# A change to a kernel

A Trainium2 kernel in raw Bass. Each change is traced through the code before it is run; then its result is given, and at the end why.

## The inputs

From the reference program:

~~~python
D_MODEL = 1024
BATCH = 1
SEQ = 512
DEPTH = 2
GRID_W = 64
CTX_LEN = 256
Q_BLOCK = 128
EPS = 1e-6
ROPE_BASE = 10000.0
H_A = 8
Q_LORA = 384
KV_LORA = 256
NOPE_A = 64
ROPE_A = 32
V_A = 64
H_B = 4
DH_B = 64
V_B = 2 * DH_B
D_FF = 2816
CONV_W = 3
QKV_B = H_B * 2 * DH_B
IN_W = Q_LORA + KV_LORA + ROPE_A + 3 * QKV_B + 2 * D_MODEL
A_HEADS = 8
HEAD_DIM = 64
A_WIDTH = A_HEADS * HEAD_DIM
IDX_HEADS = 4
IDX_DIM = 64
TOPK_MAX = 256
ATTN_SCALE = HEAD_DIM ** -0.5
IDX_SCALE = (IDX_DIM ** -0.5) * (IDX_HEADS ** -0.5)
ROPE_THETA = 500000.0
ROT_DIM = HEAD_DIM // 4
B_HEADS = 4
B_DK = 32
B_DV = 64
B_KWIDTH = B_HEADS * B_DK
B_VWIDTH = B_HEADS * B_DV
GATE_RANK = 16
GATE_TAU = 16.0
CHUNK = 64
POOL_WINDOWS = (2, 4, 8, 16)
C_GROUPS = 4
C_GROUP_DIM = 64
C_WIDTH = C_GROUPS * C_GROUP_DIM
MIX_WIDTH = A_WIDTH + B_VWIDTH + C_WIDTH
IN_WIDTH = sum(SPLIT_SIZES)
CONV_WIDTH = 3
_drawn_inputs = setup_inputs
def setup_inputs(seed=0):
    out = dict(first_inputs(seed))
    for name, value in second_inputs(seed + 1).items():
        if name != "x":
            out[name + "_2"] = value
    return out
def setup_inputs(seed=0):
    import zlib
    import numpy as np
    out = dict(_drawn_inputs(seed))
    spreads = {}
    factors = {'g_mix': 5.568,
     'g_ffn': 3.047,
     'g_q': 8.0,
     'g_kv': 8.0,
     'lam_q1': 4.593,
     'lam_k1': 4.801,
     'lam_q2': 4.577,
     'lam_k2': 5.167,
     'g_sub': 4.843,
     'conv_b': 4.653,
     'b_gate_2': 8.0,
     'gla_norm_g_2': 5.886,
     'norm2_g_2': 2.749,
     'conv_b_2': 6.677,
     'final_norm_g_2': 2.842}
    for name, (base, spread) in spreads.items():
        noise = np.random.default_rng([zlib.crc32(name.encode()), seed]).standard_normal(out[name].shape)
        drawn = base * np.exp(spread * noise) if base else spread * noise
        out[name] = __import__('jax').numpy.asarray(drawn.astype(out[name].dtype))
    for name, factor in factors.items():
        out[name] = (out[name] * factor).astype(out[name].dtype)
    return out
~~~

## The kernel

This version passes the check below. Parts that the changes do not touch are left out, as marked.

~~~python
import math
import numpy as np
import concourse.bass as bass
import concourse.mybir as mybir
from concourse.alu_op_type import AluOpType as ALU
P = 128
D = 1024
DC = D // P
CTX, SEQ = 256, 512
TOK = CTX + SEQ
LAYERS = 2
EPS = 1e-6
H_A, NOPE, ROPE_A, V_A = 8, 64, 32, 64
QK_A = NOPE + ROPE_A
Q_LORA, KV_LORA = 384, 256
H_B, DH_B = 4, 64
# ... lines 17 to 31 left out
QT = SEQ // P
# ... lines 33 to 40 left out
BANK = 512
# ... lines 42 to 94 left out
class Count:
    def __init__(self, n=0):
        self.n, self.i, self.per = n, None, 0
    def add(self, k=1):
        self.n += k
        return self
    def now(self, back=0, times=1):
        v = (self.n - back) * times
        return v if self.i is None else self.i * (self.per * times) + v
    def enter(self, i, per):
        self.i, self.per, self.start = i, per, self.n
    def leave(self, turns):
        assert self.n == self.start + self.per, (self.n, self.start, self.per)
        self.i, self.n = None, self.start + self.per * turns
# ... lines 109 to 118 left out
        for c, _ in self.counts:
# ... lines 120 to 136 left out
def lora_events(l):
# ... lines 138 to 142 left out
    events += [("norm", "spread", None), ("rot", ("dq", 1), None)] + tile_of(("dq", 3), G) + [("rot", ("dq", 2), None)]
    return events
QUERY_SCALE = {"qn": QK_A ** -0.5, "qr": QK_A ** -0.5, "dq": DH_B ** -0.5}
Q_TILES = [("qr", 0), ("qr", 1)] + [("qn", m) for m in range(4)]
def up_events(l):
    G = groups_of(l)
    after = {("qr", 0): ("dq", 3), ("qr", 1): ("qr", 0), ("qn", 0): ("qr", 1)}
# ... lines 150 to 158 left out
def rot_place(l, name, k):
    return 0 if l == 0 and name[0] == "dk" else k % 2
def odd(step):
    _, c, nk = step
    return nk == CTX and c == P
def share_of(l, i, step, two):
    if two and odd(step):
# ... lines 166 to 168 left out
    return (0.25, 0.75) if step[2] == TOK else (0.2, 0.6)
def laid_out(units, l, two):
    steps = steps_of(l)
    share = [part for i, step in enumerate(steps) for part in share_of(l, i, step, two)]
    bounds = [sum(share[:i + 1]) for i in range(len(share))]
    pieces = []
    for kind, name, g in units:
        if kind == "rot":
            pieces.append((2.5, (kind, name, g, DC - 1)))
        else:
            pieces += [(g[1] / CTX, (kind, name, g, k)) for k in range(DC)]
    total, done, at = sum(w for w, _ in pieces), 0.0, 0
    slots = [[] for _ in share]
    for w, piece in pieces:
# ... lines 183 to 188 left out
    return [slots[2 * i:2 * i + 2] for i in range(len(steps))]
def key_fills(l):
    units = []
    for m in range(H_B):
        units += tile_of(("dk", m), BOTH)
        if m:
            units.insert(len(units) - 1, ("rot", ("dk", m - 1), None))
    return laid_out(units + [("rot", ("dk", H_B - 1), None)], l, True)
def gate_fills(l):
    return laid_out([e for m in range(DC) for e in tile_of(("ga", m), groups_of(l))], l, False)
# ... lines 199 to 219 left out
IN2_AT = [LAYERS * (MIX_SLABS + OUT_SLABS) + BOTH_SLABS + FFN_SLABS + l * (IN2_SLABS + OUT_SLABS + FFN_SLABS)
          for l in range(LAYERS)]
# ... lines 222 to 238 left out
def build(nc, wstream, ada_w, c_in, params, x_in, rope_tab, pos_in, cnt_in, ada_first, c_cols, out):
    from contextlib import ExitStack
    ctx = ExitStack()
    with ctx:
# ... lines 243 to 256 left out
        mod = sb("mod", [P, LAYERS, MODS, 2])
        gain = sb("gain", [P, 2, DC, 2])
        lam_p = sb("lam_p", [P, LAYERS, 2])
        lam_e = sb("lam_e", [P, LAYERS, 2])
        neg_lam = sb("neg_lam", [P, LAYERS])
# ... lines 262 to 268 left out
        def ph(name, kb, shape, dt=F32):
            return sb(name, shape, dt, at=PH + int(kb * KB))
        FW = 48 + -(-2 * HALF * WIDE * 4 // 32) * 32 / KB
        def over_x(name, kb, shape, dt=F32):
            return sb(name, shape, dt, at=X_AT + int(kb * KB))
        ada_c = [ph("ada_c0", 112, [P, DC, C_ROWS]), over_x("ada_c1", 12, [P, ADA_VECTORS[1], D]),
                 ph("ada_c2", FW, [P, ADA_VECTORS[2], D]), ph("ada_c3", 135.75, [P, ADA_VECTORS[3], D])]
        ada_c.append(ada_c[3])
        ada_t = [[ph(f"ada_t{i}{j}", a + 4 * j, [P, D]) for j in range(ADA_SLOTS[i])]
                 for i, a in enumerate((8, 135, FW + 4, 143.75, 8))]
        first_w = [ph(f"first_w{b}", a, [P, DC, FIRST_COLS]) for b, a in enumerate((0, 72, 16, 88))]
        first_rows = [ph(f"first_rows{b}", 104 + 2 * b, [P, FIRST_COLS]) for b in range(len(first_w))]
        ada_o = ph("ada_o", 143, [P, D])
        h_hl = ph("h_hl", 0, [P, 2, DC, TOK], F32R)
        spare = {n: ph(f"spare{n}", kb, [P, 2, SLAB], F32R) for n, kb in SPARE.items()}
        def split_of(n):
# ... lines 285 to 290 stand in the diff
        kn = [ph(f"kn{l}", a, [P, H_A // 2, TOK]) for l, a in enumerate((78, 68))]
        vA = [ph(f"vA{l}", a, [P, TOK // P, H_A * V_A]) for l, a in enumerate((90, 80))]
# ... lines 293 to 298 stand in the diff
              [None, [ph(f"pT11{a}", 139 + 3 * a, [P, TOK]) for a in range(2)]]]
        pT_b = [pT[0][0][0], ph("pTb1", 60, [P, TOK])]
        ropeB = [ph(f"ropeB{l}", a, [P, 2, SEQ]) for l, a in enumerate((123, 131))]
        rot = [[ph(f"rot{l}{i}", a + 2 * i, [P, SEQ]) for i in range(2)] for l, a in enumerate((127, 135))]
        qr_far = [[[ph("qr_far000", 129, [P, CTX]), ph("qr_far001", 130, [P, CTX])],
                   [ph("qr_far010", 134, [P, CTX]), over_x("qr_far011", 23, [P, CTX])]],
                  [[over_x(f"qr_far10{i}", 18 + 3 * i, [P, CTX]) for i in range(2)],
                   [ph(f"qr_far11{i}", 145 + i, [P, CTX]) for i in range(2)]]]
        ropeA = [ph(f"ropeA{l}", a, [P, 2, SEQ]) for l, a in enumerate((131, 139))]
        cq = [ph(f"cq{l}", a, [P, 3, SEQS[l]]) for l, a in enumerate((60, 56))]
        ckv = [ph(f"ckv{l}", a, [P, 2, TOK]) for l, a in enumerate((69, 62))]
        cq_hl = [ph(f"cq_hl{l}", a, [P, 2, 3, SEQS[l]], F32R) for l, a in enumerate((105, 95))]
        ckv_hl = [over_x("ckv_hl0", 0, [P, 2, 2, TOK], F32R), ph("ckv_hl1", 107, [P, 2, 2, TOK], F32R)]
        sumL, sqL, unL = ([[ph(f"{n}{l}{i}", a + o + 3 * i, [P, TOK]) for i in range(2)] for l, a in enumerate((78, 68))]
                          for n, o in (("sumL", 0), ("sqL", 6), ("unL", 12)))
        ga = [ph(f"ga{l}", a, [P, DC, SEQS[l]]) for l, a in enumerate((78, 64))]
        def chunks(name, l, places):
            return [[ph(f"{name}{l}{i}{k}", places[4 * i + k], [P, SEQS[l]], F32R) for k in range(4)] for i in range(2)]
# ... lines 317 to 320 left out
        sumB = [[ph(f"sumB{l}{i}", a + w * i, [P, SEQS[l]]) for i in range(H_B)] for l, a, w in ((0, 105, 3), (1, 119, 2))]
        unB = [[ph(f"unB{l}{i}", a + w * i, [P, SEQS[l]]) for i in range(2)] for l, a, w in ((0, 60, 3), (1, 131, 2))]
        gate_b = [[ph(f"gate_b{l}{i}", a + w * i, [P, SEQS[l]]) for i in range(2)] for l, a, w in ((0, 138, 3), (1, 135, 2))]
        y_a, y_b = ([[ph(f"{n}{l}{i}", at[l][i], [P, SEQS[l]]) for i in range(2)] for l in range(LAYERS)]
                    for n, at in (("y_a", ((144, 51), (139, 141))), ("y_b", ((48, 54), (143, 145)))))
        m_hl = [ph(f"m_hl{l}", 0, [P, 2, DC, SEQS[l]], F32R) for l in range(LAYERS)]
# ... lines 327 to 339 left out
        uaw, ubw = ([ph(f"{n}{i}", FW + (2 * i + j) * 3.0625, [P, WIDE + 2]) for i in range(2)]
                    for j, n in enumerate(("uaw", "ubw")))
        caw, cbw, saw = (ph(n, FW + 12.25 + 3.03125 * j, [P, WIDE]) for j, n in enumerate(("caw", "cbw", "saw")))
# ... lines 343 to 363 left out
        far = ph("far", 86, [P, QT, SEQ])
        score = ph("score", 94, [P, SEQ])
        work = ph("work", 96, [P, SEQ])
        relu = [[ph(f"relu{j}{i}", a + 2 * i, [P, SEQ]) for i in range(IDX_HEADS)] for j, a in enumerate((98, 112))]
# ... lines 368 to 370 left out
        att_off_t = [ph(f"att_off{i}", a, [P, 6 * P]) for i, a in enumerate((94, 122, 138, 99))]
        att_diag = [ph(f"att_diag{i}", a, [P, SEQ]) for i, a in enumerate((97, 125, 141, 127))]
# ... lines 373 to 385 left out
        mix_hl = [ph(f"mix_hl{k}", a, [P, 2, SEQ], F32R) for k, a in enumerate((78, 82, 122, 126, 56, 66, 62, 74))]
        ps = ctx.enter_context(nc.psum_tensor("ps", [P, 8, BANK], F32))
        def col(name, j=0, w=1, rows=slice(0, P)):
# ... lines 389 to 402 left out
        def sem(name):
            return ctx.enter_context(nc.semaphore(name))
# ... lines 405 to 407 left out
        split_done = sem("split_done")
# ... lines 409 to 429 left out
        full_ready = sem("full_ready")
        hi_ready = sem("hi_ready")
        hl_ready = sem("hl_ready")
        v_step = sem("v_step")
        a_step = sem("a_step")
        x_loaded = sem("x_loaded")
# ... lines 436 to 441 stand in the diff
        merge_done = sem("merge_done")
        gate_ready = sem("gate_ready")
        s_ready = sem("s_ready")
        s_max = sem("s_max")
        p_ready = sem("p_ready")
        p_normed = sem("p_normed")
# ... lines 448 to 478 left out
        def _(sp):
# ... lines 480 to 482 left out
            def reload(turn, s):
                sp.wait_ge(split_done, turn * RAW_SLOTS + (s + 1 - RAW_SLOTS))
# ... lines 485 to 558 left out
        def _(pe):
            slab, res, sq, hl = Count(), Count(), Count(), Count()
            items, outs, norms, added = Count(), Count(), Count(), Count()
            def open_slab():
                slab.add()
                pe.wait_ge(split_done, slab.now())
# ... lines 565 to 633 left out
            def lambdas():
                pe.wait_ge(loaded, 16)
                pe.wait_ge(v_lam, LAYERS)
# ... lines 637 to 729 left out
            def mla(l):
# ... lines 731 to 744 left out
                def step(what):
# ... lines 746 to 766 left out
                project_after(up_events(l), weight, act, perm, src, {("dq", 3): dq3})
                rots.add(3)
# ... lines 769 to 785 left out
            def own_tokens(l, groups):
                return [(g[0] - (TOK - SEQS[l]), g[1]) for g in groups]
            def from_first(t, l):
                def of(k, g):
                    c = g[0] - (TOK - SEQS[l])
# ... lines 791 to 797 left out
            def attend2(l, two, scores, values, fills):
                steps = steps_of(l)
                n, maps = len(steps), 2 if two else 1
                start = res.n
                pe.wait_ge(acc_taken, start - (0 if two else 2))
                def transpose(i, a):
                    nk = steps[i][2]
                    pe.wait_ge(p_normed, normed.now() + maps * i + a + 1)
                    if maps * i + a:
                        pe.wait_ge(t_taken, items.now() + maps * i + a)
                    else:
                        pe.wait_ge(acc_taken, start)
                    transpose_tiles(prob[l][i % 2][:, a, :], nk).then_inc(t_ready, 1)
                def value(i):
                    pe.wait_ge(t_taken, items.now() + maps * (i + 1))
                    if outs.n + i:
                        pe.wait_ge(o_taken, outs.now() + i)
                    values(steps[i], i % 2, 6).then_inc(o_ready, 1)
                def next_scores(i):
                    if i + 1 < n:
                        ended = i if odd(steps[i + 1]) else i + 1
                        if exped.n + ended:
                            pe.wait_ge(p_ready, exped.now() + 2 * ended)
                        scores(steps[i + 1])
                scores(steps[0])
                for i in range(n):
                    fills(i, 0)
                    next_scores(i)
                    if two:
                        transpose(i, 0)
                        fills(i, 1)
                        if i >= 1:
                            value(i - 1)
                        transpose(i, 1)
                    else:
                        fills(i, 1)
                        transpose(i, 0)
                        if i >= 1:
                            value(i - 1)
                value(n - 1)
                items.add(maps * n)
                normed.add(maps * n)
                exped.add(2 * n)
                outs.add(n)
# ... lines 842 to 846 left out
            def pieces(nk):
                return [(a, c, min(BANK, nk - c)) for c in range(0, nk, BANK) for a in range(2)]
# ... lines 849 to 852 left out
            def filler(l, fills):
                perm, src = ropes_of(l)
                at = {}
                def fill(i, part):
                    for kind, name, g, k in fills[i][part]:
                        if kind == "rot":
                            rotate(perm(name), src(name), at[name], bank=NORM_BANK)
                            rots.add()
# ... lines 861 to 870 left out
            def attn_a(l):
                wait_rot()
                def scores(step):
                    j, c, nk = step
                    c -= TOK - SEQS[l]
                    for a, k0, n in pieces(nk):
                        r = slice(NOPE * a, NOPE * a + NOPE)
                        nc.tensor.matmul(ps[:, 2 * a + k0 // BANK + odd(step), 0:n], qn[l][r, j, c:c + P], kn[l][r, j, k0:k0 + n],
                                         start=True, stop=False)
                    for a, k0, n in pieces(nk):
                        h = 2 * j + a
                        row = ROPE_A * (h % 4)
                        if k0 == 0 or step == steps_of(1)[0] and l == 1:
                            r = slice(row, row + ROPE_A)
                            queries = qr[l][r, h // 4, c:c + P]
                        else:
# ... lines 887 to 889 left out
                            r = slice((row + P // 2) % P, (row + P // 2) % P + ROPE_A)
                            t = (step[1] - CTX) // P
                            queries = qr_far[l][h // 4][t // 2][r, (t % 2) * P:(t % 2 + 1) * P]
                        mm = nc.tensor.matmul(ps[:, 2 * a + k0 // BANK + odd(step), 0:n], queries,
                                              kr[l][r, k0:k0 + n], start=False, stop=True, tile_position=(r.start, 0))
                    mm.then_inc(s_ready, 1)
                def values(step, slot, bank):
                    j, c, nk = step
# ... lines 898 to 900 left out
                            mm = nc.tensor.matmul(ps[V_A * a:V_A * (a + 1), bank, 0:P], vA[l][:, t, h * V_A:(h + 1) * V_A],
                                                  turned(l, True, slot, a, t), start=t == 0, stop=t == nk // P - 1)
                    return mm
                attend2(l, True, scores, values, filler(l, key_fills(l)))
            def attn_b(l):
                wait_rot()
# ... lines 907 to 916 stand in the diff
                    for t in range(nk // P):
                        mm = nc.tensor.matmul(ps[:, bank, 0:P], vB[l][:, t, h * P:(h + 1) * P], turned(l, False, slot, 0, t),
                                              start=t == 0, stop=t == nk // P - 1)
                    return mm
# ... lines 921 to 927 stand in the diff
                pe.wait_ge(acc_taken, res.now())
                per = DC // slabs
                for s in range(slabs):
                    w = open_slab()
                    for j, tok in enumerate(tokens):
                        for k in range(per):
# ... lines 934 to 941 left out
            def mixed(l):
                G = groups_of(l)
                first = TOK - SEQS[l]
# ... lines 945 to 962 left out
                per = SEQS[l] // P
                tiles = H_B * per
                norms.add()
                sq.add(H_B)
                w = open_slab()
                for g in G:
                    o = open_acc(g[1])
                    for k in range(DC):
# ... lines 971 to 973 left out
                        elif g == G[-1] and k >= DC - H_B:
                            head = k - (DC - H_B)
                            if head == 0:
                                pe.wait_ge(var_ready, norms.now(back=1))
                            pe.wait_ge(sq_ready, sq.now(back=H_B - 1 - head))
                            sums_of(head, 0, per)
                pe.wait_ge(sq_ready, sq.now())
                sums_of(H_B - 1, 0, per).then_inc(sums_ready, 1)
# ... lines 982 to 1003 left out
            def chunk_sums(sums, tiles, adds, first=0):
# ... lines 1005 to 1008 left out
                for n, t in enumerate(tiles):
# ... lines 1010 to 1012 left out
            def keep_busy(times, bank=IDLE_BANK):
                for _ in range(times):
                    nc.tensor.matmul(ps[:, bank, :], col("ident", 0, P), par[:, 0:BANK], start=True, stop=True)
# ... lines 1016 to 1114 left out
            def index_logits(t, h):
# ... lines 1116 to 1118 left out
                pe.wait_ge(rot_done, rots.now() + INDEX_ROTS)
# ... lines 1120 to 1252 left out
        def _(act):
            res, acc, slab, sq, full = Count(), Count(), Count(), Count(), Count()
            norms, squared, rots, items, outs = (Count() for _ in range(5))
            merges, steps, idx, spreads = (Count() for _ in range(4))
            cut, passed = Count(), set()
            copy = ACT.Copy
# ... lines 1259 to 1271 left out
            def split_high():
# ... lines 1273 to 1281 left out
                nc.scalar.activation(split_of(n)[:, 0, :], raw[:, n % RAW_SLOTS, :], copy).then_inc(hi_split, 1)
            def pass_slab():
                slab.add()
                act.wait_ge(slab_used, slab.now())
                split_high()
            def step(ins):
                steps.add()
                ins.then_inc(a_step, 1)
                act.wait_ge(a_step, steps.now())
# ... lines 1291 to 1316 left out
            def raise_chunk(m, gains, double=False):
# ... lines 1318 to 1322 left out
                for i in range(2 if double else 1):
# ... lines 1324 to 1329 left out
                    if double and i == 0:
                        step(nc.scalar.activation(xm, xm, ACT.Identity, scale=col("g_final", m)))
                        nc.scalar.activation(h2[:, 0, m, :], xm, ACT.Identity, scale=gains(m)).then_inc(hi_ready, 1)
            def take_spread(*dsts):
                spreads.add()
                act.wait_ge(raised_spread, spreads.now())
                for i, dst in enumerate(dsts):
                    ins = nc.scalar.activation(dst[:, :], ps[:, ACC_BANKS + i, :], copy)
                ins.then_inc(rs_ready, 1)
            def highs(chunks, src, dst, groups, shift=None):
                for k in range(chunks):
                    full.add()
                    act.wait_ge(full_ready, full.now())
                    for g in groups:
                        c = slice(g[0], g[0] + g[1])
                        if shift is None:
                            ins = nc.scalar.activation(dst(k)[:, c], src(k)[:, c], copy)
# ... lines 1347 to 1349 left out
            def span(groups):
                return slice(groups[0][0], groups[-1][0] + groups[-1][1])
# ... lines 1352 to 1355 left out
            def block_rows(b):
                summed.add()
                act.wait_ge(block_summed, summed.now())
                nc.scalar.activation(first_rows[b][:, :], ps[:, FIRST_BANKS[b], :], copy).then_inc(rows_ready, 1)
            summed = Count()
            def lambdas():
                bring(lam_e[:, :, :].rearrange("p l j -> p (l j)"), take(2 * LAYERS, False), ACT.Exp)
            def settle(l, kind, name, g, bank=None):
                first = TOK - SEQS[l]
                if kind == "rot":
                    o = take(SEQ, False, bank)
                    k = rots.n
                    rots.add()
                    if l == 0 and name[0] == "dk":
# ... lines 1370 to 1373 left out
                else:
# ... lines 1375 to 1377 left out
                    own, both = slice(g[0] - first, g[0] - first + g[1]), slice(g[0], g[0] + g[1])
                    if kind == "kr":
                        d = kr[l][:, both]
                    elif kind in ("ckv", "kn", "dk"):
                        d = {"ckv": ckv, "kn": kn, "dk": dk}[kind][l][:, m, both]
                    else:
                        d = {"cq": cq, "dq": dq, "qr": qr, "qn": qn, "ga": ga}[kind][l][:, m, own]
# ... lines 1385 to 1388 left out
            def mla(l):
                G = groups_of(l)
                first = TOK - SEQS[l]
# ... lines 1392 to 1404 left out
                for k0 in range(0, DC, 4):
                    if l == 0 and k0:
                        block_rows(1)
                        block_rows(3)
                    highs(4, lambda k: unN[k % 2], lambda k: h_hl[:, 0, k0 + k, :], BOTH,
                          lambda k, g: mod[:, l, k0 + k, which(g)])
                for n, (kind, name, g) in enumerate(lora_events(l)):
# ... lines 1412 to 1415 left out
                    elif name == "squares":
                        squares(lambda k: cq[l][:, k, :], 3, [(0, SEQS[l])], sumL[l][0], sqL[l])
                        squares(lambda k: ckv[l][:, k, :], 2, BOTH, sumL[l][1], sqL[l])
                    elif name == "sums":
                        roots((SEQS[l] + TOK) // P)
                    else:
                        highs(3, lambda k: unL[l][k % 2], lambda k: cq_hl[l][:, 0, k, :], [(0, SEQS[l])])
# ... lines 1423 to 1428 left out
            def attend2(l, two, fills):
                steps = steps_of(l)
                maps = 2 if two else 1
                def exps(i):
                    if i == len(steps):
                        return
                    nk, st = steps[i][2], stat[:, i % 2, :]
                    for a in range(2):
                        act.wait_ge(s_max, maxed.now() + 2 * i + a + 1)
                        nc.scalar.activation(prob[l][i % 2][:, a, 0:nk], banks(2 * a + odd(steps[i]), nk), ACT.Exp, bias=st[:, a:a + 1],
                                             scale=-1.0, accum_out=st[:, 2 + a:3 + a]).then_inc(p_ready, 1)
                def taken(i, a):
                    nk = steps[i][2]
                    act.wait_ge(t_ready, items.now() + maps * i + a + 1)
                    if i >= 2:
                        act.wait_ge(o_ready, outs.now() + i - 1)
                    if l == 0:
                        d, o = (pT[l][i % 2][a] if two else pT_b[i % 2])[:, 0:nk], banks(4, nk)
                    elif i % 2:
                        d, o = pT[l][1][a][:, 0:nk], banks(4, nk)
                    else:
                        d, o = x[:, 3 * a:3 * a + 3, 0:CTX], banks(4, nk).rearrange("p (c n) -> p c n", n=CTX)
                    nc.scalar.activation(d, o, copy).then_inc(t_taken, 1)
                def fill(i, part):
                    for kind, name, g, k in fills[i][part]:
                        if k == DC - 1:
                            settle(l, kind, name, g, bank=NORM_BANK)
                exps(0)
                for i in range(len(steps)):
                    fill(i, 0)
                    if two:
                        taken(i, 0)
                        fill(i, 1)
                        exps(i + 1)
                        taken(i, 1)
                    else:
# ... lines 1465 to 1470 stand in the diff
            maxed = Count()
            def attn_a(l):
                attend2(l, True, key_fills(l))
                act.wait_ge(o_taken, outs.now())
# ... lines 1475 to 1485 stand in the diff
                for _ in range(slabs - 1):
                    pass_slab()
                for t in range(n):
                    o, last = take(width, t == n - 1, bank=t), t == n - 1
                    if scale is None:
                        bring(dst(t), o, closes=last)
                    else:
                        bring(dst(t), o, ACT.Identity, closes=last, scale=scale(t))
            def mixed(l):
                G = groups_of(l)
                first = TOK - SEQS[l]
                own = lambda g: slice(g[0] - first, g[0] - first + g[1])
# ... lines 1498 to 1500 left out
                for h in range(H_B):
                    squares(lambda k: dq[l][:, h, :], 1, [(0, SEQS[l])], sumB[l][h], None)
# ... lines 1503 to 1517 left out
                roots(H_B * SEQS[l] // P)
                gate(1)
                highs(2, lambda k: unB[l][k], lambda k: oB_hl[l][0][k][:, :], [(0, SEQS[l])])
                branch_a(0)
                highs(2, lambda k: unB[l][k], lambda k: oB_hl[l][0][2 + k][:, :], [(0, SEQS[l])])
# ... lines 1523 to 1535 left out
                for m in range(DC):
                    if m < DC - 1:
                        pass_slab()
# ... lines 1539 to 1544 left out
            def merged_high(l, k):
                act.wait_ge(merge_done, merges.now() + k + 1)
                nc.scalar.activation(m_hl[l][:, 0, k, :], ga[l][:, k, :], copy).then_inc(hi_ready, 1)
            def which(g):
                return slice(0, 1) if g[0] == CTX else slice(1, 2)
# ... lines 1550 to 1563 left out
            def gated(m, n):
# ... lines 1565 to 1567 left out
                nc.scalar.activation(g_hl[:, 0, m, 0:n], cb[:, 0:n], copy).then_inc(hi_ready, 1)
            def ffn2(l):
                for m in range(FC):
                    full.add()
                    convs.add()
                    pass_slab()
                    if m == 0:
                        roots(QT)
                    pass_slab()
# ... lines 1577 to 1580 left out
                if l < LAYERS - 1:
# ... lines 1582 to 1584 left out
            def down(gains, turns, double=False):
                if turns:
                    act.dma_start(pos[:, :], pos_in).then_inc(rope_in, 16)
                for m in range(DC):
                    for _ in range(3):
                        pass_slab()
# ... lines 1591 to 1596 left out
            angs = Count()
            def ffn_both(l):
# ... lines 1599 to 1601 left out
                def tile(m, j):
# ... lines 1603 to 1612 left out
                    nc.scalar.activation(gw_hl[:, 0, m, :], cbw[:, :], copy).then_inc(hi_ready, 1)
                for half in range(2):
# ... lines 1615 to 1620 left out
                    for m in range(DC):
                        for t in range(m * HALF, (m + 1) * HALF):
                            if t % SLAB_TILES == SLAB_TILES - 1 and t < DC * HALF - 1:
                                pass_slab()
# ... lines 1625 to 1637 left out
            def in2(l):
# ... lines 1639 to 1659 left out
                def projections(events, j, beside=None):
                    for kind, name, g in events:
# ... lines 1662 to 1672 left out
                        else:
                            o = take(SEQ, False)
                            if j >= 2:
                                act.wait_ge(rot_done, rots.now() + j - 1)
# ... lines 1677 to 1715 left out
            def mix_high(k):
                nc.scalar.activation(mix_hl[k][:, 0, :], mix[:, k, :], copy).then_inc(hi_ready, 1)
# ... lines 1718 to 1733 left out
            def dsa(l):
# ... lines 1735 to 1751 left out
                for i in range(n):
# ... lines 1753 to 1756 left out
                    nc.scalar.activation(pT2[i % 2][:, :, 0:nk], ps[:, 4:6, 0:nk], copy).then_inc(t_taken, 1)
# ... lines 1758 to 1792 left out
        def _(dve):
# ... lines 1794 to 1796 left out
            rots, spreads, scored, exped = (Count() for _ in range(4))
            cut, passed = Count(), set()
            def split_low(k=1):
                for _ in range(k):
                    n = cut.n
                    if passes_over(n, passed):
                        continue
                    cut.add()
                    if n >= N_SLABS:
                        return
                    if any(n in slabs for slabs in POOL_SLABS):
                        continue
                    if any(n == slabs.stop for slabs in POOL_SLABS):
                        dve.wait_ge(split_done, n)
                    if n == ADA_AHEAD:
                        ada_tiles(1, sum(ADA_AFTER[j] for j in ADA_AFTER if j < n), ADA_AFTER[n])
                    dve.wait_ge(hi_split, n + 1)
                    nc.vector.tensor_tensor(split_of(n)[:, 1, :], raw[:, n % RAW_SLOTS, :],
                                            split_of(n)[:, 0, :].bitcast(F32), ALU.subtract).then_inc(split_done, 1)
                    if n in ADA_AFTER and n != ADA_AHEAD:
                        if n == min(ADA_AFTER):
                            dve.wait_ge(c_ready, 2)
                        ada_tiles(1, sum(ADA_AFTER[j] for j in ADA_AFTER if j < n), ADA_AFTER[n])
                        if n == max(ADA_AFTER):
                            add_bias(1)
# ... lines 1822 to 1870 left out
            def low(src, dst, shift=None):
                dve.wait_ge(hi_ready, his.add().now())
                if shift is None:
                    ins = nc.vector.tensor_tensor(dst[1], src, dst[0].bitcast(F32), ALU.subtract)
                else:
                    for c, value in shift:
                        ins = nc.vector.scalar_tensor_tensor(dst[1][:, c], src[:, c], value, dst[0][:, c].bitcast(F32),
# ... lines 1878 to 1882 left out
            def scale_rows(segs, un):
                at, j, last = 0, 0, None
                for K, groups, _, src, gains, shift, dst in segs:
                    c = span(groups)
                    for k in range(K):
# ... lines 1888 to 1890 left out
                        for g in groups:
                            cg = slice(g[0], g[0] + g[1])
                            ins = nc.vector.scalar_tensor_tensor(u[:, cg], src(k, cg), gains(k, g),
# ... lines 1894 to 1917 left out
            def raised_low(m, gains, sums):
                if gains is not None:
                    dve.wait_ge(hi_ready, his.add().now())
                    nc.vector.scalar_tensor_tensor(h2[:, 1, m, :], x[:, m, CTX:TOK], gains(m), h2[:, 0, m, :].bitcast(F32),
                                                   ALU.mult, ALU.subtract).then_inc(hl_ready, 1)
# ... lines 1923 to 1954 left out
            def lat_col(g):
                return slice(0, 1) if g[0] == CTX else slice(1, 2)
# ... lines 1957 to 1983 left out
            def start():
                nc.vector.memset(mod[:, LAYERS - 1, :, :], 0.0)
                dve.wait_ge(loaded, 16)
                for l in range(LAYERS):
# ... lines 1988 to 1991 left out
                for l in range(LAYERS):
                    v(nc.vector.scalar_tensor_tensor(neg_lam[:, l:l + 1], lam_e[:, l, 1:2], -lam_init(l), lam_e[:, l, 0:1],
                                                     ALU.add, ALU.subtract))
# ... lines 1995 to 2017 left out
            def own_span(l):
                return [(0, SEQS[l])]
# ... lines 2020 to 2024 left out
            def turn(l, name):
                kind, m = name
                k = rots.n
                rots.add()
                if kind == "kr":
                    dst, tab = kr[l][:, CTX:TOK], ropeA[l]
                elif kind == "qr":
                    dst, tab = qr[l][:, m, SEQS[l] - SEQ:], ropeA[l]
                elif kind == "dq":
                    dst, tab = dq[l][:, m, SEQS[l] - SEQ:], ropeB[l]
                else:
                    dst, tab = dk[l][:, m, CTX:TOK], ropeB[l]
                dve.wait_ge(acc_taken, res.now())
                rope(dst, rot[l][rot_place(l, name, k)][:, :], tab[:, 0, :], tab[:, 1, :]).then_inc(rot_done, 1)
            def settle(l, kind, name, g):
# ... lines 2040 to 2042 left out
                elif closes_slab(name, g):
                    split_low()
            def mla(l):
                def seg(k0, n):
                    return (n, BOTH, D, lambda k, c: x[:, k0 + k, c], lambda k, g: gain[:, 0, k0 + k, lat_col(g)],
                            lambda k, g: mod[:, l, k0 + k, lat_col(g)],
                            lambda k, c: (h_hl[:, 0, k0 + k, c], h_hl[:, 1, k0 + k, c]))
                if l == 0:
                    add_squares([(DC, BOTH, D)], sumN, sqN)
                    split_low(SPLIT_SLOTS)
# ... lines 2053 to 2077 left out
                split_low()
                res.add(TOK // P)
            def far_queries(l):
                for m in range(2):
                    for i in range(2):
                        c = SEQS[l] - SEQ + i * CTX
                        for row in (0, P // 2):
# ... lines 2085 to 2091 stand in the diff
                    dve.wait_ge(s_ready, scored.now() + i + 1)
                    for a in range(2):
                        nc.vector.tensor_reduce(st[:, a:a + 1], banks(2 * a + odd(steps[i]), steps[i][2]), AX.X, ALU.min)\
                            .then_inc(s_max, 1)
                def out_tile(i):
                    dve.wait_ge(o_ready, outs.now() + i + 1)
                    output(steps[i], 6).then_inc(o_taken, 1)
                def fill(i):
                    for part in fills[i]:
                        for kind, name, g, k in part:
                            if k == DC - 1:
                                settle(l, kind, name, g)
                maxima(0)
                if far and l == 1:
                    far_queries(l)
                for i in range(len(steps)):
                    dve.wait_ge(p_ready, exped.now() + 2 * (i + 1))
                    normalise(steps[i], stat[:, i % 2, :], prob[l][i % 2])
                    if i + 1 < len(steps):
                        maxima(i + 1)
                    if far and l == 0 and i == 0:
                        far_queries(l)
# ... lines 2114 to 2119 stand in the diff
                exped.add(2 * len(steps))
                outs.add(len(steps))
            def attn_a(l):
                def normalise(step, st, p):
                    nk = step[2]
                    v(nc.vector.reciprocal(st[:, 4:6], st[:, 2:4]))
# ... lines 2126 to 2128 left out
                def output(step, bank):
                    j, c, _ = step
                    c -= TOK - SEQS[l]
                    return nc.vector.tensor_copy(qn[l][:, j, c:c + P], ps[:, bank, 0:P])
                attend2(l, normalise, output, key_fills(l), True)
                for k in range(4):
# ... lines 2135 to 2141 stand in the diff
                    nk = step[2]
                    v(nc.vector.reciprocal(st[:, 4:6], st[:, 2:4]))
                    v(nc.vector.tensor_scalar(st[:, 5:6], st[:, 5:6], neg_lam[:, l:l + 1], None, ALU.mult))
                    v(nc.vector.tensor_scalar(p[:, 0, 0:nk], p[:, 0, 0:nk], st[:, 4:5], None, ALU.mult))
                    nc.vector.scalar_tensor_tensor(p[:, 0, 0:nk], p[:, 1, 0:nk], st[:, 5:6], p[:, 0, 0:nk], ALU.mult, ALU.add)\
                        .then_inc(p_normed, 1)
                def output(step, bank):
# ... lines 2149 to 2155 stand in the diff
                def head(h):
                    return (1, own_span(l), 2 * DH_B, lambda k, c: dq[l][:, h, c], lambda k, g: gsub[:, :], None,
                            lambda k, c: (oB_hl[l][0][h][:, c], oB_hl[l][1][h][:, c]))
                heads_b = [head(h) for h in range(H_B)]
                brief = [seg[0:3] for seg in heads_b]
                merged = Count()
                def gate():
                    split_low()
# ... lines 2164 to 2166 left out
                def branch_b():
                    split_low()
# ... lines 2169 to 2208 left out
                for m in range(DC):
                    for g in G:
                        closes = g == G[-1]
                        take_residual(m, g, mod[:, l, 2 * DC + m, lat_col(g)], OUT1_AT[l] + m if closes else None)
                        if closes and m < DC - 1:
                            split_low()
                        add_part(m, g, sumN[0], sqN, TOK - SEQS[l])
                    if m == DC - 2:
                        split_low()
# ... lines 2218 to 2223 left out
            def ffn(l, n):
# ... lines 2225 to 2229 left out
                for m in range(FC):
                    j = m % 2
                    split_low()
# ... lines 2233 to 2235 left out
                    split_low()
# ... lines 2237 to 2252 left out
            def take_residual(m, g, gate, slab):
                res.add()
                if slab is None:
                    dve.wait_ge(part_ready, parts.add().now())
# ... lines 2257 to 2259 left out
                if gate is None:
                    ins = nc.vector.tensor_tensor(xm, xm, o, ALU.add)
                else:
                    ins = nc.vector.scalar_tensor_tensor(xm, o, gate, xm, ALU.mult, ALU.add)
                ins.then_inc(acc_taken, 1)
                dve.wait_ge(acc_taken, res.now())
            def ffn2(l):
# ... lines 2267 to 2269 left out
                for m in range(FC):
# ... lines 2271 to 2273 left out
                    split_low()
# ... lines 2275 to 2279 left out
                    split_low()
                    take_scaled(ub[j][:, 0:SEQ], FFN2_AT[l] + 2 * m + 1, rs_up[:, :])
                    gated(m, ub[j][:, 0:SEQ])
                last = l == LAYERS - 1
                down(DOWN2_AT[l], None, None if last else (lambda m: col(f"norm1{l + 1}", m)), 1, not last)
            def down(first, l, gains, sums, turns):
                for m in range(DC):
                    split_low(2)
                    take_residual(m, LAT[0], None if l is None else mod[:, l, 5 * DC + m, 0:1], first + 3 * m + 2)
                    split_low()
# ... lines 2290 to 2292 left out
            copied, parts = Count(), Count()
# ... lines 2294 to 2423 left out
            def best_keys():
                tril, above = col("tril", 0, P), col("above", 0, P)
                v(nc.vector.tensor_scalar(far[:, 0, 0:P], above, -1.0, None, ALU.mult))
                for t in range(1, QT):
                    nk = (t + 1) * P
                    diag = slice(t * P, nk)
                    for h in range(IDX_HEADS):
# ... lines 2431 to 2435 left out
                        else:
                            ins = nc.vector.scalar_tensor_tensor(score[:, 0:nk], r, wi[:, t, h:h + 1], score[:, 0:nk],
# ... lines 2438 to 2457 left out
            def distances(lev):
# ... lines 2459 to 2463 left out
                if lev < len(HALVES) - 1:
                    nc.vector.tensor_tensor(later(qd, lev), cum[:, :, half:b], mid(half), ALU.subtract).then_inc(lev_d, 1)
                    nc.vector.tensor_tensor(earlier(kd, lev), cum[:, :, 0:half], mid(half), ALU.subtract).then_inc(lev_d, 1)
# ... lines 2467 to 2480 left out
            def gla(l):
# ... lines 2482 to 2486 left out
                dve.wait_ge(rot_done, rots.now())
                for p in range(2):
                    pairs.add()
                    dve.wait_ge(att_ready, pairs.now())
                    for h in range(2):
                        ins = nc.vector.tensor_tensor(blocks(att_diag[2 * p + h][:, :]), blocks(ps[:, 3 * h + 2, :]), causal,
                                                      ALU.mult)
                    ins.then_inc(att_masked, 1)
            def dsa(l):
# ... lines 2496 to 2505 left out
                def normalise(i):
# ... lines 2507 to 2572 left out
        def _(pool):
            steps = Count()
            def v(ins):
                steps.add()
                ins.then_inc(g_step, 1)
                pool.wait_ge(g_step, steps.now())
            def split_low(n):
                pool.wait_ge(hi_split, n + 1)
                nc.gpsimd.tensor_tensor(split_of(n)[:, 1, :], raw[:, n % RAW_SLOTS, :],
                                        split_of(n)[:, 0, :].bitcast(F32), ALU.subtract).then_inc(split_done, 1)
# ... lines 2583 to 2589 left out
            for l in range(LAYERS):
                slabs = iter(POOL_SLABS[l])
                result, table, copied = pooled[l]
                pool.wait_ge(split_done, POOL_SLABS[l].start)
# ... lines 2594 to 2603 left out
                pool.wait_ge(split_done, POOL_SLABS[l].start + 2)
# ... lines 2605 to 2618 left out
                for c in range(2):
                    ins = nc.gpsimd.tensor_tensor(tmp[c][:, :], tmp[c][:, :], uc[:, c, PAD:], ALU.subtract)
# ... lines 2621 to 2708 left out
def weight_stream(a):
# ... lines 2710 to 2740 left out
    for l in range(LAYERS):
# ... lines 2742 to 2749 left out
        parts = {"qn": np.ascontiguousarray(uq[:, :, 0:NOPE]).reshape(Q_LORA, -1),
# ... lines 2751 to 2768 left out
        for step, m in ((gate, 0), (gate, 1), (branches, 0), (branches, 1)):
# ... lines 2770 to 2779 left out
    for l in range(LAYERS):
# ... lines 2781 to 2783 left out
        parts = np.zeros((D, P), np.float32)
# ... lines 2785 to 2833 left out
~~~

## The check

Each version is built for the chip and then run in the instruction-level simulator with its race detector on. The run must end, and the outputs must be finite and agree with the reference within bounds. A version can fail by a data race, a semaphore race, a deadlock, NaN or inf, wrong values, a read of memory that it has not written, or a refusal by the build. The simulator fills memory that was never written with NaN and refuses most reads of bytes that still belong to an earlier tile. The race detector takes semaphore waits and drains, with what follows from them, as order. Queue order serves between TensorE's matmuls and transposes, except in the row-tile case below; on another engine it does not order a compute instruction's write after an earlier compute instruction's read, whatever the distance. It also counts as data races, when nothing orders them, two engines on one PSUM bank and 32-partition quadrant, reads included; two matmuls from different row tiles of one tiling mode into one bank and quadrant; and two Pool instructions in which different Q7 cores both read or both write the same 16 partitions, the cores being counted from each operand's start partition. A wait on an engine's compute instruction covers its earlier compute instructions. Most reads of SBUF or PSUM bytes last written under another tensor's name are refused, padding included.

## Change 1, to the kernel above

~~~diff
--- before.py
+++ after.py
@@ -285,6 +285,7 @@
             return spare[n][:, :, :] if n in SPARE else split[:, place_of(n)]
         M = 48
         SEQS = (TOK, SEQ)
+        DK_HI_0 = (69, 135, 138, 141)
         dq = [ph(f"dq{l}", 48, [P, H_B, SEQS[l]]) for l in range(LAYERS)]
         qn = [ph(f"qn{l}", a, [P, H_A // 2, SEQS[l]]) for l, a in enumerate((60, 56))]
         qr = [ph(f"qr{l}", a, [P, 2, SEQS[l]]) for l, a in enumerate((72, 64))]
@@ -293,6 +294,12 @@
         kr = [ph(f"kr{l}", a, [P, TOK]) for l, a in enumerate((102, 92))]
         dk = [over_x("dk0", 0, [P, H_B, TOK]), ph("dk1", 107, [P, H_B, TOK])]
         vB = [over_x("vB0", 12, [P, TOK // P, H_B * P]), ph("vB1", 95, [P, TOK // P, H_B * P])]
+        dq_lo = [ph(f"dq_lo{l}", 48, [P, H_B, SEQS[l]], F32R) for l in range(LAYERS)]
+        dk_lo = [over_x("dk_lo0", 0, [P, H_B, TOK], F32R), ph("dk_lo1", 107, [P, H_B, TOK], F32R)]
+        dq_hi = [[ph(f"dq_hi{l}{i}", a, [P, SEQS[l]], F32R) for i, a in enumerate(places)]
+                 for l, places in enumerate(((63, 66), (137, 145)))]
+        dk_hi = [[ph(f"dk_hi{l}{i}", a, [P, TOK], F32R) for i, a in enumerate(places)]
+                 for l, places in enumerate((DK_HI_0, (58, 61, 131, 134)))]
         prob = [[ph(f"prob{l}{i}", a + 6 * i, [P, 2, TOK]) for i in range(2)] for l, a in enumerate((105, 119))]
         pT = [[[ph(f"pT00{a}", 117 + 3 * a, [P, TOK]) for a in range(2)],
                [over_x("pT010", 20, [P, TOK]), ph("pT011", 131, [P, TOK])]],
@@ -436,6 +443,8 @@
         x_first = sem("x_first")
         rot_done = sem("rot_done")
         rope_in = sem("rope_in")
+        b_high = sem("b_high")
+        b_low = sem("b_low")
         far_ready = sem("far_ready")
         conv_done = sem("conv_done")
         silu_done = sem("silu_done")
@@ -907,10 +916,18 @@
                 def scores(step):
                     h, c, nk = step
                     c -= TOK - SEQS[l]
-                    for a, k0, n in pieces(nk):
-                        r = slice(DH_B * a, DH_B * a + DH_B)
-                        mm = nc.tensor.matmul(ps[:, 2 * a + k0 // BANK + odd(step), 0:n], dq[l][r, h, c:c + P], dk[l][r, h, k0:k0 + n],
-                                              start=True, stop=True)
+                    if halved.n < H_B * l + h + 1:
+                        halved.add()
+                        pe.wait_ge(b_low, 2 * halved.n)
+                    parts = ((dq_hi[l][h % 2], dk_hi[l][h]), (dq_hi[l][h % 2], dk_lo[l][:, h, :]),
+                             (dq_lo[l][:, h, :], dk_hi[l][h]))
+                    for k0 in range(0, nk, BANK):
+                        n = min(BANK, nk - k0)
+                        for i, (q, k) in enumerate(parts):
+                            for a in range(2):
+                                r = slice(DH_B * a, DH_B * a + DH_B)
+                                mm = nc.tensor.matmul(ps[:, 2 * a + k0 // BANK + odd(step), 0:n], q[r, c:c + P], k[r, k0:k0 + n],
+                                                      start=i == 0, stop=i == len(parts) - 1)
                     mm.then_inc(s_ready, 1)
                 def values(step, slot, bank):
                     h, c, nk = step
@@ -921,7 +938,7 @@
                 attend2(l, False, scores, values, filler(l, gate_fills(l)))
             maps, normed, exped = Count(), Count(), Count()
             asked = [False] * LAYERS
-            rots = Count()
+            rots, halved = Count(), Count()
             def wait_rot():
                 pe.wait_ge(rot_done, rots.now())
             def token_major(t, tokens, n, slabs, ends=True):
@@ -1465,6 +1482,8 @@
                         exps(i + 1)
                         fill(i, 1)
                         taken(i, 0)
+                        if steps[i][0] + 1 < H_B and i % (len(steps) // H_B) == 0:
+                            high_halves(l, steps[i][0] + 1)
                 items.add(maps * len(steps))
                 maxed.add(2 * len(steps))
                 outs.add(len(steps))
@@ -1475,11 +1494,16 @@
                 act.wait_ge(rot_done, rots.now())
                 for k in range(4):
                     nc.scalar.activation(oA_hl[l][0][k][:, :], qn[l][:, k, :], copy).then_inc(hi_ready, 1)
-                for _ in range(3):
+                pass_slab()
+                high_halves(l, 0)
+                for _ in range(2):
                     pass_slab()
                 if l == 0:
                     act.wait_ge(mod_ready, 2)
                 token_major(TOK // P, 512, 1, lambda t: vB[l][:, t, :])
+            def high_halves(l, h):
+                nc.scalar.activation(dq_hi[l][h % 2][:, :], dq[l][:, h, :], copy).then_inc(b_high, 1)
+                nc.scalar.activation(dk_hi[l][h][:, :], dk[l][:, h, :], copy).then_inc(b_high, 1)
             def attn_b(l):
                 attend2(l, False, gate_fills(l))
             def token_major(n, width, slabs, dst, scale=None):
@@ -2085,7 +2109,15 @@
                             to = P // 2 - row
                             nc.vector.tensor_copy(qr_far[l][m][i][to:to + P // 2, :], qr[l][row:row + P // 2, m, c:c + CTX])\
                                 .then_inc(far_ready, 1)
-            def attend2(l, normalise, output, fills, far=False):
+            def low_halves(l, h):
+                halved.add(2)
+                dve.wait_ge(b_high, halved.now())
+                nc.vector.tensor_tensor(dq_lo[l][:, h, :], dq[l][:, h, :], dq_hi[l][h % 2][:, :].bitcast(F32), ALU.subtract)\
+                    .then_inc(b_low, 1)
+                nc.vector.tensor_tensor(dk_lo[l][:, h, :], dk[l][:, h, :], dk_hi[l][h][:, :].bitcast(F32), ALU.subtract)\
+                    .then_inc(b_low, 1)
+            halved = Count()
+            def attend2(l, normalise, output, fills, far=False, halves=False):
                 steps = steps_of(l)
                 def maxima(i):
                     st = stat[:, i % 2, :]
@@ -2114,6 +2146,8 @@
                     if i >= 1:
                         fill(i - 1)
                         out_tile(i - 1)
+                    if halves and steps[i][0] + 1 < H_B and i % (len(steps) // H_B) == 1:
+                        low_halves(l, steps[i][0] + 1)
                 fill(len(steps) - 1)
                 out_tile(len(steps) - 1)
                 scored.add(len(steps))
@@ -2135,7 +2169,9 @@
                     if k == 3:
                         dve.wait_ge(hl_ready, his.now())
                     low(qn[l][:, k, :], (oA_hl[l][0][k][:, :], oA_hl[l][1][k][:, :]))
-                split_low(4)
+                split_low()
+                low_halves(l, 0)
+                split_low(3)
                 res.add(TOK // P)
             def attn_b(l):
                 def normalise(step, st, p):
@@ -2149,7 +2185,7 @@
                     h, c, _ = step
                     c -= TOK - SEQS[l]
                     return nc.vector.tensor_copy(dq[l][:, h, c:c + P], ps[:, bank, 0:P])
-                attend2(l, normalise, output, gate_fills(l))
+                attend2(l, normalise, output, gate_fills(l), halves=True)
             def mixed(l):
                 G = groups_of(l)
                 v(nc.vector.tensor_scalar(gsub[:, :], col(f"g_sub{l}"), 1.0 - lam_init(l), None, ALU.mult))
~~~

### Trace

1. The hunks, in order.
- Buffers: `DK_HI_0`; `dq_lo` and `dk_lo` as F32R names over `dq` and `dk`; `dq_hi` (two slots per layer) and `dk_hi` (four per layer).
- Semaphores: `b_high`, `b_low`.
- PE `attn_b.scores`: a wait on `b_low`, then three accumulating F32R products per bank. A PE `halved` count is added.
- ACT `attend2`: `high_halves` for the next head, on the single-map path.
- ACT `attn_a` tail: `pass_slab(); high_halves(l, 0)`, then two more `pass_slab()`. `high_halves` is defined here.
- DVE: `low_halves`, its count, and the `halves` parameter of `attend2`.
- DVE `attn_a` tail: `split_low(4)` becomes 1, then `low_halves(l, 0)`, then 3. `attn_b` passes `halves=True`.

2. Layer 0 addresses, in KiB past PH. A row of TOK is 768*4 = 3 KiB. `dq_hi` takes 63..66 and 66..69; `dk_hi` takes 69..72, 135..138, 138..141 and 141..144. `qn0` starts at 60 with four rows of 3 KiB: k=0 at 60, k=1 at 63, k=2 at 66, k=3 at 69. So `dq_hi[0][0]` is exactly `qn[0][:, 1]`, and `dk_hi[0][0]` is exactly `qn[0][:, 3]`. `pTb1` at 60..63, `prob` at 105..117 and `ga0` at 78..102 stay clear. The places of `oA_hl` are left out.

3. Layer 1: a row of SEQ is 2 KiB and `qn1` covers 56..64. `dk_hi[1][0]` at 58..61 covers `qn1` rows k=1 and half of k=2. `dq_hi[1][0]` at 137..139 is the old `rot1` slot 1. ACT's `act.wait_ge(rot_done, rots.now())` covers the DVE reads of that slot.

4. PE scores: do two row tiles meet in one bank? For a=0 the rows are 0..63 and the bank is 0 or 1; for a=1 they are 64..127 and the bank is 2 or 3. `2 * a + k0 // BANK + odd(step)` keeps them apart. For nk=768, k0=0 has n=512 and k0=512 has n=256. Each bank gets start on i=0 and stop on i=2, always from one row tile, so sums are not cleared midway. The dropped lo*lo term is small.

5. Counts, head 0 of layer 0: PE waits `b_low >= 2`; DVE waits `b_high >= 2` and supplies two increments. Head 1 in layer 0, taking six steps per head: ACT makes its highs at i=0 after `taken(0, 0)`, DVE its lows at i=1 on `b_high >= 4`, and PE wants `b_low >= 4` when it issues scores(6) at i=5. Middle: head 2 is made at i=6 and 7, needed for scores(12). Last: head 3 is made at i=12 and 13, needed for scores(18). `steps[i][0] + 1 < H_B` stops after it. Layer 1 begins at eight increments on both sides. Could these block? At i=0 ACT needs only step 0's transpose, which DVE's normalise(0) feeds, so no cycle appears.

6. Reuse of `dq_hi[l][0]` by head 2 at i=6: ACT has waited for `t_ready` of step 6. PE issues that transpose after scores(7), so all head 0 scores, up to step 5, are complete. DVE's earlier read of the slot came before `b_low`, on which PE had waited. That write is ordered.

7. Names: `dq_lo` is written over `dq` by an instruction that reads the same addresses, and its `b_high` wait follows ACT's read. Later `output` rewrites single column blocks as `dq`, after the scores for those columns. Other blocks remain `dq_lo` while needed. Subtracting with an SBUF F32R output is what `low` already does, so the operands match an existing form. `dk_lo` is read only under its own name in the new scores.

8. Next, the first `high_halves(l, 0)`. Which instructions still read `qn` then? ACT's `activation(oA_hl[l][0][k], qn[l][:, k, :], copy)` reads all four rows and increments `hi_ready`. DVE then runs `low(qn[l][:, k, :], ...)` for k=0..3; each waits for `hi_ready` and reads `qn` again. The question is what makes ACT wait for those reads before it writes at 63 and 69.

9. Between them ACT has only `pass_slab()`: `act.wait_ge(slab_used, slab.now())`, then `split_high()`. Let N be the first slab of vB's projection. PE opens it with `pe.wait_ge(split_done, slab.now())`, after `pe.wait_ge(acc_taken, res.now())`. The low split of N was made ahead, since slots are refilled when an earlier slab is released. In DVE's program it stands in or before the key fills, hence before the four `low` calls. The first split after them, the `split_low()`, is for a slab after N. So PE's `split_done` wait reaches only DVE work before the lows.

10. Could `acc_taken` or `o_taken` carry the order? The last `out_tile` and all fills precede the lows in DVE order, so those values reach no further. Could loading the new raw slab carry it? `reload` waits for `split_done` at `s + 1 - RAW_SLOTS`, again an earlier slab. The rest of `split_high` and of PE `token_major` is left out; the printed waits give no path.

11. The increments after the DVE reads include `hl_ready` from `low`, then the new `split_done` and `b_low`. ACT waits for none of them before `high_halves(l, 0)`. `if k == 3: dve.wait_ge(hl_ready, his.now())` orders DVE against its own lows and holds nothing on ACT. In the other direction, `b_high` protects DVE's later reads of the halves, not its earlier reads of `qn`.

12. Would timing hide it? A projection slab probably takes longer than the DVE lows, so values could come out right. The detector wants semaphore order, however. With DVE reading `qn[0][:, 3, :]` at 69..72 and ACT writing `dk_hi[0][0]` there, the pair is unordered on every schedule. ACT's own read of `qn[0][:, 1, :]` against its write of `dq_hi[0][0]` at 63 has the same gap, because queue order on ACT does not order a write after an earlier read. The Trainium skill's PSUM page calls ScalarE's queue strict FIFO, but the check's rule on write after read governs here.

13. Head 1's copies at i=0 land on 66..69 and 135..138. ACT has then waited for `t_ready`, PE for `p_normed`, and DVE issued that normalisation after the lows. Those are ordered, so the fault is confined to head 0's copies.

14. Weighing: counts, banks, names and progress close. The head 0 copies over live `qn` rows lack a wait in both layers, first met in layer 0 before `attn_b`. The forecast is a data race report there; the omitted lines of `split_high` and PE `token_major` are a place where a closing wait could stand.

Verdict before the run: it fails with a data race (chance of passing: 20 in 100).

### Result

The version failed with a data race.

~~~text
RaceCondition: Single-core race (core 0)
WRITE(dq_hi00_118) without proper synchronization with prior op READ(qn0_100) which is DVE instruction #397, but this WRITE is only synchronized with DVE instructions through #395.
Prior Instruction I-20183 : DVE TensorTensor wait:S[hi_ready]>=15 out=[dt.float32r@oA_hl011_184_set:[[768, 128], [1, 768]]] in=[dt.float32@qn0_100_set+768:[[3072, 128], [1, 768]], dt.float32@oA_hl001_180_set:[[768, 128], [1, 768]]] op=AluOpType.subtract  update:S[hl_ready]++1
Current Instruction I-15505 : ACT Activation out=[dt.float32r@dq_hi00_118_set:[[768, 128], [1, 768]]] in=[dt.float32@dq0_98_set:[[3072, 128], [1, 768]], 0, 1, 0] func=ActivationFunctionType.Copy  update:S[b_high]++1
~~~

## Trying a fix

Steps 8 to 12 found it: READ(qn0_100), DVE #397 waiting for `hi_ready` 15, is the k=1 `low`; ACT's write of dq_hi00 is ordered only through #395. A DVE signal after all four lows must hold ACT, in both layers; a memset of spent `stat` columns carries it.

~~~diff
--- before.py
+++ after.py
@@ -446,4 +446,5 @@
         b_high = sem("b_high")
         b_low = sem("b_low")
+        qn_read = sem("qn_read")
         far_ready = sem("far_ready")
         conv_done = sem("conv_done")
@@ -1496,4 +1497,5 @@
                     nc.scalar.activation(oA_hl[l][0][k][:, :], qn[l][:, k, :], copy).then_inc(hi_ready, 1)
                 pass_slab()
+                act.wait_ge(qn_read, l + 1)
                 high_halves(l, 0)
                 for _ in range(2):
@@ -2170,4 +2172,5 @@
                         dve.wait_ge(hl_ready, his.now())
                     low(qn[l][:, k, :], (oA_hl[l][0][k][:, :], oA_hl[l][1][k][:, :]))
+                nc.vector.memset(stat[:, 0, 4:6], 0.0).then_inc(qn_read, 1)
                 split_low()
                 low_halves(l, 0)
~~~

The memset follows all four lows, which waited for ACT's copies, so one wait orders both sets of `qn` reads before head 0's writes. DVE needs only the earlier `hi_ready` increments to get there, so no cycle appears. The `hl_ready` wait covers old reads of the `stat` columns, and `b_high` orders their next writes. The main risk is a second fault, such as an address clash with a left-out tensor or a name refusal. Chance of passing: 73 in 100.

The patched version passed the check.

The run confirms that one wait per layer on `qn_read` orders the copies; the patched version was not run on a chip. It cures the fault and orders a little more than it must: both head 0 copies now wait for four lows, though layer 0's `dq_hi` lies only on row 1. "must hold ACT, in both layers" says too much of layer 1: there `dk_hi` covers row 1 and half of row 2, and `dq_hi` covers no `qn` row, so a signal after the k=2 low would do. "DVE needs only the earlier `hi_ready` increments" leaves out that DVE also waits at k=3 for `hl_ready`, which its own earlier lows raise; no cycle follows.

## Why change 1 failed

The deciding rule, that a write after another engine's read needs an order made by semaphore waits or drains, comes from the stated check. Before the change ACT only read `qn` at this place, so the lows needed no signal back to it.

A chip has the hazard too: the Trainium skill's architecture overview calls unsynchronised access to the same memory by independent engines a real hazard. An early copy would corrupt the low half of attention A's output.

The trace in hindsight. The forecast before the run was right, with the right cause. Steps 8 to 11 decided it.

Step 5 is false in "At i=0 ACT needs only step 0's transpose": `exps(i + 1)` stands before `taken(i, 0)`, so ACT also needs step 1's `s_max`. PE issues scores(1) before that transpose, so no cycle follows.

Steps 9 and 10 rested on left-out lines for the slab timing; "only synchronized with DVE instructions through #395" settles that doubt for layer 0. Step 12's second gap, ACT's own read of row 1, is not named by the message. The patched version closes it, since DVE's lows waited for `hi_ready` before the memset that ACT awaits. The failing run stopped in layer 0, so a race in layer 1 is inferred from the same code and not shown.

To carry over. When a new buffer is laid over an operand that another engine still reads, find a chain of semaphore waits or drains, direct or through other engines, that leads from the last of those reads to the write. A wait on the slab pipeline may reach only work placed ahead of those reads.
